# A change to a kernel

A Trainium2 kernel in raw Bass. Each change is traced through the code before it is run; then its result is given, and at the end why.

## The inputs

From the reference program:

~~~python
D_MODEL = 1024
BATCH = 1
SEQ = 512
DEPTH = 2
GRID_W = 64
CTX_LEN = 256
HEAD_DIM = 64
NORM_EPS = 1e-6
POOL_WIDTH = D_MODEL // 4
POOL_WINDOWS = (2, 4, 8, 16)
POOL_GROUP = POOL_WIDTH // 4
GLA_WIDTH = D_MODEL // 4
GLA_DK = 64
GLA_DV = 64
GLA_HEADS = GLA_WIDTH // GLA_DV
GLA_GATE_RANK = 16
GLA_GATE_NORM = 16.0
GLA_CHUNK = 64
ATTN_WIDTH = D_MODEL // 2
ATTN_Q_HEADS = ATTN_WIDTH // HEAD_DIM
ATTN_KV_HEADS = ATTN_Q_HEADS // 4
ATTN_KV_WIDTH = ATTN_KV_HEADS * HEAD_DIM
Q_BLOCK = 128
ROPE_THETA = 10000.0
MLP_HIDDEN = 4 * D_MODEL
IN_SIZES = (POOL_WIDTH,
            GLA_HEADS * GLA_DK, GLA_HEADS * GLA_DK,
            GLA_WIDTH, GLA_WIDTH,
            GLA_GATE_RANK, GLA_GATE_RANK,
            ATTN_WIDTH, ATTN_KV_WIDTH, ATTN_KV_WIDTH)
IN_WIDTH = sum(IN_SIZES)
MIX_WIDTH = POOL_WIDTH + GLA_WIDTH + ATTN_WIDTH
DEPTH_2 = 1
SSM_EXPAND = 2
SSM_D_INNER = SSM_EXPAND * D_MODEL
SSM_HEAD_DIM = 64
SSM_N_HEADS = SSM_D_INNER // SSM_HEAD_DIM
CONV_K = 4
def setup_inputs(seed=0):
    out = dict(first_inputs(seed))
    for name, value in second_inputs(seed + 1).items():
        if name != "x":
            out[name + "_2"] = value
    return out
def setup_inputs(seed=0):
    import zlib
    import numpy as np
    out = dict(_drawn_inputs(seed))
    spreads = {}
    factors = {'b_gate': 3.379,
     'g_gla': 3.49,
     'g_q': 8.0,
     'g_k': 8.0,
     'norm_mix_post_2': 2.725,
     'ssm_D_2': 7.011}
    for name, (base, spread) in spreads.items():
        noise = np.random.default_rng([zlib.crc32(name.encode()), seed]).standard_normal(out[name].shape)
        drawn = base * np.exp(spread * noise) if base else spread * noise
        out[name] = __import__('jax').numpy.asarray(drawn.astype(out[name].dtype))
    for name, factor in factors.items():
        out[name] = (out[name] * factor).astype(out[name].dtype)
    return out
~~~

## The kernel

This version passes the check below. Parts that the changes do not touch are left out, as marked.

~~~python
from contextlib import ExitStack
import numpy as np
import concourse.bass as bass
from concourse import mybir
P = 128
D = 1024
KT = D // P
HALF = 512
CTX_TILES, LAT_TILES = 2, 4
TILES = CTX_TILES + LAT_TILES
CTX = CTX_TILES * P
LAT = LAT_TILES * P
TOK = TILES * P
HEADS_Q, HEADS_KV, HD = 8, 2, 64
# ... lines 15 to 26 left out
class Stage:
    def __init__(self, core, name):
        self.core, self.nc, self.name = core, core.nc, name
        self.held = ExitStack()
        self.sems, self.first = [], []
    def __enter__(self):
        return self
    def sem(self, what, at=1):
        s = self.nc.alloc_semaphore(f"{self.name}_{what}")
        self.sems.append(s)
        self.first.append(at)
        return s
    def sb(self, what, shape, dt=F32):
        return self.held.enter_context(self.nc.sbuf_tensor(f"{self.name}_{what}", shape, dt))
# ... lines 41 to 48 left out
        self.core.spent = self.sems
# ... lines 50 to 54 left out
        self.eng, self.sem, self.n, self.base = eng, sem, 0, 0
# ... lines 56 to 67 left out
class Pair:
# ... lines 69 to 72 left out
    def rows(self, first, count, at):
        return Pair(*(x[:, bass.ds(first, count), at].rearrange("p a n -> p (a n)") for x in (self.hi, self.lo)))
# ... lines 75 to 80 left out
class Ring:
# ... lines 82 to 90 left out
        self.before = 0
        self.streams = streams
        self.at = 0
    def shape(self, n):
        _, _, per, count = self.streams[n]
# ... lines 96 to 102 left out
        _, src, _, _ = self.streams[n]
        ap = src[bass.ds(index, 1)].rearrange("a p n -> p (a n)")
        sp.dma_start(self.raw[slot][:], ap).then_inc(self.loaded[slot], 16)
    def first(self, sp, n, before=0):
        if n < len(self.streams):
            slots = self.shape(n)[2]
            held = self.shape(n - 1)[2] if n else 0
# ... lines 110 to 113 left out
    def stream(self, sp, name, beside=None):
        n = self.at
        assert self.streams[n][0] == name
        per, count, slots, _ = self.shape(n)
# ... lines 118 to 139 left out
        per, count, _, _ = self.shape(self.at)
# ... lines 141 to 143 left out
        per, _, slots, pairs = self.shape(self.at)
# ... lines 145 to 161 left out
        per, _, _, pairs = self.shape(self.at)
# ... lines 163 to 165 left out
        _, _, slots, pairs = self.shape(self.at)
# ... lines 167 to 172 left out
        _, _, slots, pairs = self.shape(self.at)
# ... lines 174 to 179 left out
        per, count, _, _ = self.shape(self.at)
# ... lines 181 to 196 left out
        per, count, slots, _ = self.shape(self.at)
# ... lines 198 to 203 left out
def setup(c, a, ctx):
    nc = c.nc
    def sb(name, shape, dt=F32):
        return ctx.enter_context(nc.sbuf_tensor(name, shape, dt))
    c.ps = ctx.enter_context(nc.psum_tensor("banks", [P, 8, HALF], F32))
# ... lines 209 to 212 left out
    c.after = c.const[:, 3 * P:4 * P]
# ... lines 214 to 218 left out
    c.eps = c.const[:, 20 * P:20 * P + 1]
# ... lines 220 to 231 left out
    with Stage(c, "setup") as st:
        loads = st.sem("loads")
# ... lines 234 to 254 left out
        self.c, self.rows = c, st.sb("mod_rows", [4, 2, HALF])
        self.rows_ready, self.cols_full, self.cols_read = (st.sem(x) for x in ("mod_rows_ready", "mod_cols_full", "mod_cols_read"))
    def slab(self, pe, i, u, m, before=0):
# ... lines 258 to 269 left out
    def columns(self, pe, g, before=0):
# ... lines 271 to 280 left out
    def cols_out(self, dve, g, at, before=0):
# ... lines 282 to 293 left out
    def __init__(self, c, st, src, groups, passes=1):
# ... lines 295 to 301 left out
    def load(self, sp, i, j, last=True):
# ... lines 303 to 342 left out
def modulation_start(c, name, a, vectors):
    nc, ring = c.nc, c.ring
    with Stage(c, name) as st:
# ... lines 346 to 349 left out
        x_loads, turned, placed, squared, added, cleared = (st.sem(x) for x in ("x_loads", "turned", "placed", "squared", "added", "cleared"))
# ... lines 351 to 417 left out
class Vectors:
    def __init__(self, c, st, parts, bias, gains):
        self.c, self.parts, self.bias, self.gains, self.made = c, parts, bias, gains, st.sem("vectors_made")
    def make(self, dve):
# ... lines 422 to 424 left out
        nc.vector.tensor_tensor(c.mod[:, m0:m1].rearrange("p m k v -> p (m k) v"),
                                c.raw[:, 16 * m0:16 * m1].rearrange("p (m v) -> p m v", v=2),
                                self.bias[:, KT * m0:KT * m1].unsqueeze(2).to_broadcast([P, n, 2]), ALU.add).then_inc(self.made, 1)
# ... lines 428 to 438 left out
class Norm:
    def __init__(self, c, st, n, first, hl=None, hc=None, diag=None):
        self.c, self.n, self.first, self.both = c, n, first, first == 0
# ... lines 442 to 470 left out
    def on_scalar(self, act):
        c, nc, n = self.c, self.c.nc, self.n
        act.wait_ge(self.sums, 2)
        nc.scalar.activation(self.root[:, self.first:], c.ps[:, 7, CTX + self.first:CTX + TILES], ACT.Sqrt, bias=c.eps, scale=1.0 / D).then_inc(self.root_ready, 1)
# ... lines 475 to 480 left out
    def on_vector(self, dve):
        c, nc, n, first = self.c, self.c.nc, self.n, self.first
        wide = [P, self.count, P]
        dve.wait_ge(self.root_ready, 2)
        nc.vector.reciprocal(self.rec[:, first:], self.root[:, first:]).then_inc(self.rec_ready, 1)
# ... lines 486 to 488 left out
        def scale(k):
# ... lines 490 to 510 left out
def final_norm_apply(c, name, a, vectors):
    nc = c.nc
    first = CTX_TILES
    s = slice(first, TILES)
    with Stage(c, name) as st:
# ... lines 516 to 522 left out
        T4, sb, sem = LAT_TILES, st.sb, st.sem
        ws = sb("ws", [P, KT, 64])
        ws_pair = sbuf_pair(st.held.enter_context, nc, f"{name}_ws_pair", [P, KT, 64])
        rows = sb("rows", [64, LAT])
        bias = sb("bias", [P, NH])
# ... lines 528 to 531 left out
        loads, ws_split, full, turned, taken, summed, soft, ready, cums, chain = (sem(x) for x in
# ... lines 533 to 535 left out
        with st.block() as block:
            @block.sync
            def _(sp):
                sp.dma_start(ws[:], a["w_rates"]).then_inc(loads, 16)
                sp.dma_start(bias[:, 0:SSM_H], a["ssm_dt_bias_2"].to_broadcast([P, SSM_H])).then_inc(loads, 16)
                sp.dma_start(bias[:, SSM_H:], a["gdn_dt_bias_2"].to_broadcast([P, GDN_H])).then_inc(loads, 16)
                sp.dma_start(alog[:, 0:SSM_H], a["ssm_A_log_2"].to_broadcast([P, SSM_H])).then_inc(loads, 16)
                sp.dma_start(alog[:, SSM_H:], a["gdn_A_log_2"].to_broadcast([P, GDN_H])).then_inc(loads, 16)
                sp.dma_start(R[:, R_SKIP, :, 0:SSM_H], a["ssm_D_2"].unsqueeze(1).to_broadcast([P, T4, SSM_H])).then_inc(loads, 16)
# ... lines 545 to 569 left out
            def _(act):
                act.wait_ge(loads, 97)
                nc.scalar.activation(ws_pair.hi[:], ws[:], ACT.Copy).then_inc(ws_split, 1)
                nc.scalar.activation(alog[:], alog[:], ACT.Exp).then_inc(taken, 1)
                act.wait_ge(sums, 2)
                nc.scalar.activation(root[:, s], c.ps[:, 0, s], ACT.Sqrt, bias=c.eps, scale=1.0 / D).then_inc(root_ready, 1)
                act.wait_ge(step, 3)
                nc.scalar.activation(small[:, 2, s], small[:, 1, s], ACT.Sqrt, bias=c.eps, scale=1.0 / D).then_inc(root_ready, 1)
                for k in range(KT):
                    act.wait_ge(scaled, k + 2)
                    nc.scalar.activation(c.hT.hi[:, k, :], hl[:, k % 2, :], ACT.Identity, bias=c.mod[:, 0, k, 0:1]).then_inc(rounded, 1)
                act.wait_ge(full, 2)
                nc.scalar.activation(rows[:], c.ps[0:64, 1, :], ACT.Copy).then_inc(taken, 1)
# ... lines 583 to 585 left out
                nc.scalar.activation(e[:], raw_all[:, :, 32:48], ACT.Exp, scale=-1.0).then_inc(taken, 1)
# ... lines 587 to 589 left out
                nc.scalar.activation(v[:], v[:], ACT.Exp, scale=-1.0).then_inc(soft, 1)
                act.wait_ge(soft, 3)
                nc.scalar.activation(v[:], v[:], ACT.Ln, bias=1.0).then_inc(soft, 1)
                for n, k in enumerate((R_IN, R_OUT, R_LAST)):
                    act.wait_ge(cums, n + 2)
                    nc.scalar.activation(R[:, k], c.ps[:, 5 + n, 0:T4 * NH].rearrange("p (t n) -> p t n", t=T4), ACT.Exp).then_inc(soft, 1)
            @block.vector
            def _(dve):
# ... lines 598 to 600 left out
                nc.vector.tensor_tensor(ws_pair.lo[:], ws[:], ws_pair.hi[:].bitcast(F32), ALU.subtract).then_inc(ws_split, 1)
                nc.vector.tensor_tensor(gg[:], g, c.gain[:, 0, :, 0], ALU.mult)
                dve.wait_ge(root_ready, 2)
                nc.vector.reciprocal(rec[:, s], root[:, s]).then_inc(rec_ready, 1)
# ... lines 605 to 609 left out
                nc.vector.reciprocal(small[:, 3, s], small[:, 2, s]).then_inc(step, 1)
# ... lines 611 to 617 left out
                def scale(k):
# ... lines 619 to 623 left out
                scale(0)
                for k in range(KT):
                    if k + 1 < KT:
                        scale(k + 1)
                    dve.wait_ge(rounded, k + 2)
                    nc.vector.scalar_tensor_tensor(out=c.hT.lo[:, k, :], in0=hl[:, k % 2, :], scalar=c.mod[:, 0, k, 0:1],
                                                   in1=c.hT.hi[:, k, :].bitcast(F32), op0=ALU.add, op1=ALU.subtract).then_inc(split, 1)
# ... lines 631 to 638 left out
                nc.vector.tensor_tensor(u[:, :, 0:SSM_H], raw_all[:, :, 0:SSM_H], bias[:, 0:SSM_H].unsqueeze(1).to_broadcast([P, T4, SSM_H]), ALU.add)
                nc.vector.tensor_tensor(u[:, :, SSM_H:], raw_all[:, :, 48:64], bias[:, SSM_H:].unsqueeze(1).to_broadcast([P, T4, GDN_H]), ALU.add).then_inc(summed, 1)
# ... lines 641 to 647 left out
                link(nc.vector.reciprocal(R[:, R_STEP, :, SSM_H:], e[:]))
# ... lines 649 to 651 left out
def rows_product(c, pe, lhs, tiles, i, u0, kslabs, full, read, read_first, mods=None):
    nc, ring = c.nc, c.ring
    for j in range(kslabs):
        w, freed = ring.slab(pe, i, u0 + j)
        for n, (t, c0) in enumerate(tiles):
# ... lines 657 to 667 left out
def projection(c, name, l, a, cond, at, vectors, vectors_next):
    nc, ring = c.nc, c.ring
    lat, ctx = list(range(CTX_TILES, TILES)), list(range(CTX_TILES))
# ... lines 671 to 676 left out
    def read_first(g, n):
        held = [h for h in range(g) if n < len(groups[h])]
        return read_before[held[-1]] + n + 2 if held else None
    with Stage(c, name) as st:
        ring.hold_pairs(st, ahead=True)
        wr = st.sb("wr", [P, KT, 32])
# ... lines 683 to 688 stand in the diff
        mods = VectorSums(c, st, a[f"s_vec_{name}"], 8)
        norm = Norm(c, st, 0, 0, mods.acc[:, 0], mods.acc[:, 1, 0].rearrange("p (a f) -> p a f", a=2))
        with st.block() as block:
            @block.sync
            def _(sp):
# ... lines 694 to 699 stand in the diff
                ring.stream(sp, name, beside)
            @block.tensor
            def _(pe):
# ... lines 703 to 720 left out
                pe.wait_ge(qk_read_dve, 5 - ctx_from)
                for g in range(3):
# ... lines 723 to 728 stand in the diff
                norm.on_scalar(act)
                for u in range(16):
                    piece = u
                    if piece < 4:
                        ring.wait_used(act, 0, u)
                        nc.scalar.activation(c.gqk[:, piece, CTX:], c.ps[:, 2 * (piece % 3), :], ACT.Copy,
                                             scale=HD ** -0.5 if piece < 2 else 1.0).then_inc(qk_read, 1)
                    elif piece % 4 == 3:
                        g = piece // 4 - 1
                        for n, (t, c0) in enumerate(groups[g]):
# ... lines 739 to 746 left out
                    if u == 3:
                        act.wait_ge(r_done, 2)
                        nc.scalar.activation(c.rT[0:32, CTX:], c.ps[0:32, 2, :], ACT.Copy).then_inc(qk_read, 1)
                        nc.scalar.activation(c.rT[0:32, 0:CTX], c.ps[0:32, 3, 0:CTX], ACT.Copy).then_inc(qk_read, 1)
                act.wait_ge(read, sum(len(x) for x in groups) + 1)
                act.wait_ge(qk_read, 7)
            @block.gpsimd
            def _(pool):
# ... lines 755 to 760 stand in the diff
                nc.vector.memset(c.rT[32:33, :], 1.0).then_inc(row_set, 1)
                dve.wait_ge(wr_loaded, 17)
                nc.vector.tensor_copy(wr_pair.hi[:], wr[:]).then_inc(wr_split, 1)
                dve.wait_ge(wr_split, 2)
                nc.vector.tensor_tensor(wr_pair.lo[:], wr[:], wr_pair.hi[:].bitcast(F32), ALU.subtract).then_inc(wr_split, 1)
                for u in range(4):
                    if u >= ctx_from:
                        ring.wait_used(dve, 0, u)
                        nc.vector.tensor_scalar(c.gqk[:, u, 0:CTX], c.ps[:, 2 * (u % 3) + 1, 0:CTX],
                                                HD ** -0.5 if u < 2 else 1.0, None, ALU.mult).then_inc(qk_read_dve, 1)
# ... lines 771 to 783 left out
def gla(c, name, l, a, first):
    nc = c.nc
    C = TILES
    s0 = first * P
    nb = C - first
    parts = [(t, min(4, C - t)) for t in range(first, C, 4)]
# ... lines 790 to 796 stand in the diff
        Q = qd[:, 0:2, :].rearrange("p d n -> p (d n)").rearrange("p (b a t f) -> p b a t f", b=2, a=2, f=64)
        r1, r2, r3 = (sb(x, [P, C * 512]) for x in ("r1", "r2", "r3"))
        t0_ = r1[:].rearrange("p (t n) -> p t n", t=C)
# ... lines 800 to 805 left out
        S = r3[:, 0:5 * 512].rearrange("p (c d f) -> p c d f", c=5, d=4)
# ... lines 807 to 810 left out
        st_ = sb("st", [P, 3, C * GLA_H])
        grow = sb("grow", [P, 64])
        loads, cleared, logits, exps, la_ready, b_full, b_ready = (sem(x) for x in
            ("loads", "cleared", "logits", "exps", "la_ready", "b_full", "b_ready"))
# ... lines 815 to 820 left out
        nqk = 10
        bands = sb("bands", [P, 5, 4, P])
        wp = sb("wp", [P, 2, P])
        rope = sb("rope", [P, 2, LAT_TILES, 32])
        m_ = [sb(f"m{n}", [P, TOK]) for n in range(2)]
# ... lines 826 to 831 stand in the diff
            qk_sq = [(x[:, first:], r3[:, 0:4 * nqk * HD], qk_stat[:, 0, first * nqk:]),
                     (x[:, 0:first, kv0:], r2[:, 0:first * (nqk * HD - kv0)],
                      qk_stat[:, 0, 0:first * nqk].rearrange("p (t h) -> p t h", h=nqk)[:, :, HEADS_Q:])]
        else:
            qk_sq = [(x[:, 0:4], r3[:, 0:4 * nqk * HD], qk_stat[:, 0, 0:4 * nqk]), (x[:, 4:6], r2[:, 0:2 * nqk * HD], qk_stat[:, 0, 4 * nqk:])]
        pool_spans = [(CTX_TILES, C), (0, CTX_TILES)][:1 if first else 2]
        pool_cols = [slice(CTX, TOK), slice(0, CTX)][:1 if first else 2]
        U = len(pool_cols)
# ... lines 840 to 845 stand in the diff
            return [0, 1, 2, 3, 4, 5] if d == 0 else [1, 0, 5, 4, 3, 2]
# ... lines 847 to 856 stand in the diff
                sp.dma_start(g_qk[:, 8:10, :], a["g_k"][l:l + 1, :].unsqueeze(1).to_broadcast([P, 2, HD])).then_inc(qk_loads, 16)
                sp.dma_start(rope[:], a["rope"].rearrange("p (s t f) -> p s t f", s=2, t=LAT_TILES)).then_inc(qk_loads, 16)
# ... lines 859 to 863 left out
            def _(pe):
                def pool_means(pair):
# ... lines 866 to 869 left out
                    for n, (t0, t1) in enumerate(pool_spans):
                        for gg_ in range(2):
                            g = 2 * pair + gg_
                            for t in range(t0, t1):
                                same = 0 if t == t0 else 2 if t == t1 - 1 else 1
                                terms = [(t, same)] + [(t - 1, 3)] * (t > t0) + [(t + 1, 4)] * (t < t1 - 1)
                                for e, (src, kind) in enumerate(terms):
# ... lines 877 to 880 left out
                def pool_mix(pair):
                    pe.wait_ge(wp_loads, 16 * 4 + 1)
                    pe.wait_ge(moved, 2 * U + 1)
                    if pair:
# ... lines 885 to 893 stand in the diff
                    for dp in range(4):
                        last = nc.tensor.matmul(c.ps[:, t, dp * P:(dp + 1) * P], la[:, t, dp * P:(dp + 1) * P],
# ... lines 896 to 905 left out
                for lev in range(1, 2 * LEVELS + 1):
# ... lines 907 to 909 left out
                    for j, (t0, count) in enumerate(parts):
# ... lines 911 to 934 left out
                for t in range(first, C):
                    for p_ in range(2):
# ... lines 937 to 942 left out
                        for e, (x, y) in enumerate(terms):
# ... lines 944 to 951 left out
            def _(act):
                def pool_moved(pair):
                    for n, s in enumerate(pool_cols):
                        act.wait_ge(means, U * pair + n + 2)
                        nc.scalar.activation(m_[pair][:, s], c.ps[:, 6 + n, 0:s.stop - s.start], ACT.Copy).then_inc(moved, 1)
                def pool_out(pair):
                    for n, s in enumerate(pool_cols):
# ... lines 959 to 975 stand in the diff
                    nc.scalar.activation(bT[:, :, t * P:(t + 1) * P], c.ps[:, t, :].rearrange("p (d f) -> p d f", d=4), ACT.Copy).then_inc(b_ready, 1)
                act.wait_ge(b_ready, C + 1)
                for lev in range(1, 2 * LEVELS + 1):
                    act.wait_ge(diff, lev + 1)
# ... lines 980 to 985 stand in the diff
                nc.scalar.activation(qd[:], bT[:], ACT.Exp).then_inc(decays, 1)
                for t in range(C):
                    for dp in range(4):
                        col = t * P + last_col[dp // 2]
                        last = nc.scalar.activation(kd[:, dp, t * P:(t + 1) * P], bT[:, dp, t * P:(t + 1) * P], ACT.Exp,
                                                    scale=-1.0, bias=bT[:, dp, col:col + 1])
                    last.then_inc(decays, 1)
                for d in range(2):
                    bl = bT[:, 2 * d:2 * d + 2, :].rearrange("p d (t f) -> p d t f", f=P)[:, :, :, last_col[d]]
                    nc.scalar.activation(ebl[:, 2 * d:2 * d + 2, :], bl, ACT.Exp).then_inc(decays, 1)
# ... lines 996 to 1002 left out
                nc.scalar.activation(sq[:, first * 256:], r2[:, first * 256:C * 256], ACT.Square).then_inc(o_sq, 1)
                nc.scalar.activation(gg[:, first:], c.tok[:, first:, C_GG:C_GG + 256].rearrange("p t (h e) -> p t h e", h=4), ACT.Silu).then_inc(o_sq, 1)
                act.wait_ge(gated, 2)
# ... lines 1006 to 1011 stand in the diff
                    blk = lambda x: x[:, :, s0:].rearrange("p a (b f) -> p a b f", f=2 * m)
# ... lines 1013 to 1016 left out
                    for pr in range(2):
                        lo, hi = b_[:, pr, :, 0:m], b_[:, pr, :, m:2 * m]
                        ref = b_[:, pr, :, edge:edge + 1].to_broadcast(list(lo.shape))
                        if d == 0:
                            nc.gpsimd.tensor_tensor(E_[:, pr, :, 0:m], ref, lo, ALU.subtract)
                            last = nc.gpsimd.tensor_tensor(E_[:, pr, :, m:2 * m], hi, ref, ALU.subtract)
                        else:
# ... lines 1024 to 1037 stand in the diff
                              for j in range(2))
                    nc.vector.tensor_tensor(rot[:, 0], x1, sn, ALU.mult)
# ... lines 1040 to 1049 stand in the diff
                        sq_ = sq_.rearrange("p (t h e) -> p t h e", t=first, e=HD)
# ... lines 1051 to 1073 stand in the diff
                    ch0 = first + 2 * (n // 2)
                    nc.vector.tensor_tensor(A[:, ch0:ch0 + 2, :, n % 2].rearrange("p t a f -> p (t a) f"), c.ps[:, n, :].rearrange("p (h f) -> p h f", h=4),
                                            c.ident.unsqueeze(1).to_broadcast([P, 4, P]), ALU.mult).then_inc(own_read, 1)
                def decayed(lev):
# ... lines 1078 to 1083 left out
                    if lev > 2:
                        dve.wait_ge(a_full, (lev - 2) * M + 1)
# ... lines 1086 to 1097 stand in the diff
                    for j, (t0, count) in enumerate(parts):
                        dve.wait_ge(a_full, (lev - 1) * M + j + 2)
# ... lines 1100 to 1117 left out
                rotate(4)
                rotate(5)
# ... lines 1120 to 1140 left out
                dve.wait_ge(o_sq, 2)
                nc.vector.tensor_reduce(st_[:, 0, 4 * first:], sq[:, first * 256:].rearrange("p (n e) -> p n e", e=64), AX, ALU.add).then_inc(gated, 1)
# ... lines 1143 to 1148 stand in the diff
                                             gg[:, first:].rearrange("p t h e -> p (t h) e"), ALU.mult))
                link(nc.vector.tensor_tensor(c.tok[:, first:, 0:256].rearrange("p t (h e) -> p t h e", h=4), o[:, first:],
                                             grow[:].unsqueeze(1).unsqueeze(1).to_broadcast([P, C - first, 4, 64]), ALU.mult))
def attention(c, name, l, a, update_ctx):
    nc = c.nc
    first = 0 if update_ctx else CTX_TILES
    C = TILES
    units = [((h,), t) for t in range(CTX_TILES, C) for h in range(HEADS_Q)]
    if update_ctx:
        lat, ctx = units, [((4 * g + odd, 4 * g + 2 + odd), t) for t in range(CTX_TILES) for g in range(2) for odd in range(2)]
        units = [u for n in range(len(ctx) // 2) for u in lat[8 * n:8 * n + 8] + ctx[2 * n:2 * n + 2]]
    prep = [(t, "keys") for t in range(C)] + [(t, "heads") for t in range(first, C)]
    with Stage(c, name) as st:
        sb, sem = st.sb, st.sem
        kdup = sb("kdup", [P, C, 2 * HEADS_KV, HD])
        qs = sbuf_pair(st.held.enter_context, nc, f"{name}_qs", [P, HEADS_Q // 2, (C - first) * P])
        ks = sbuf_pair(st.held.enter_context, nc, f"{name}_ks", [P, HEADS_KV, TOK])
        vs = sb("vs", [P, C, HEADS_KV, HD + 1])
# ... lines 1167 to 1173 left out
        def keys(t):
            return CTX_TILES if t < CTX_TILES else TILES
        def wide_before(n):
            return sum(1 for _, t in units[:n] if keys(t) > 4)
        def outs_before(n):
            return sum(len(heads) for heads, _ in units[:n])
        def blocks(n):
            heads, t = units[n]
            return [(j, s) for j in range(len(heads)) for s in range(keys(t))]
# ... lines 1183 to 1189 left out
        with st.block() as block:
            @block.scalar
            def _(act):
                for n, (t, what) in enumerate(prep):
                    src, pair = prepared(n)
                    act.wait_ge(turned, n + 2)
                    nc.scalar.activation(pair.hi, src, ACT.Copy, scale=1.0 if what == "keys" else HD ** -0.5).then_inc(rounded, 1)
                def exp(n):
# ... lines 1198 to 1201 left out
                    for j in range(len(units[n][0])):
                        last = nc.scalar.activation(p_[:, n % 2, j * w:(j + 1) * w], scored_in(n)[:, j * w:(j + 1) * w], ACT.Exp, bias=sm[:, 0, n, j:j + 1])
# ... lines 1204 to 1217 left out
            def _(dve):
# ... lines 1219 to 1222 left out
                nc.vector.tensor_copy(vs[:, :, :, 0:HD], c.tok[:, :, C_AV:C_AV + P].rearrange("p t (g e) -> p t g e", g=HEADS_KV)).then_inc(v_ready, 1)
                for n, (t, what) in enumerate(prep):
                    src, pair = prepared(n)
                    dve.wait_ge(rounded, n + 2)
                    nc.vector.scalar_tensor_tensor(out=pair.lo, in0=src, scalar=1.0 if what == "keys" else HD ** -0.5,
                                                   in1=pair.hi.bitcast(F32), op0=ALU.mult, op1=ALU.subtract).then_inc(split, 1)
                def row_max(n):
                    dve.wait_ge(scored, n // 2 + 2)
                    heads = len(units[n][0])
                    nc.vector.tensor_reduce(sm[:, 0, n, 0:heads], scored_in(n).rearrange("p (j f) -> p j f", j=heads), AX, ALU.max, negate=True).then_inc(maxed, 1)
                def unit_out(n):
                    heads, t = units[n]
                    dve.wait_ge(o_full, n + 2)
                    for j, h in enumerate(heads):
                        col = 256 + (HD + 1) * j
                        nc.vector.reciprocal(sm[:, 1, n, j:j + 1], c.ps[:, 5 + 2 * (n % 2), col + HD:col + HD + 1]).then_inc(inverted, 1)
# ... lines 1239 to 1261 left out
            def _(pe):
# ... lines 1263 to 1272 left out
                def scores(m):
                    heads, t = units[2 * m]
# ... lines 1275 to 1285 left out
                def weighted(n):
                    heads, t = units[n]
# ... lines 1288 to 1311 left out
def turn_heads(c, name, first):
    nc = c.nc
    with Stage(c, name) as st:
# ... lines 1315 to 1321 left out
        with st.block() as block:
# ... lines 1323 to 1339 left out
            def _(dve):
                for n, (k, t0, t1) in enumerate(units):
                    dve.wait_ge(placed, n + 2)
                    nc.vector.tensor_tensor(c.mix.lo[:, 2 + k, t0 * P:t1 * P], source(n), c.mix.hi[:, 2 + k, t0 * P:t1 * P].bitcast(F32),
                                            ALU.subtract).then_inc(split, 1)
# ... lines 1345 to 1350 left out
        last = product3(nc, c.ps[:, b, :], w[:, k * P:(k + 1) * P], x[:, k, lat], k == 0, k == KT - 1)
# ... lines 1352 to 1355 left out
def out_product(c, name, first):
# ... lines 1357 to 1359 left out
    with Stage(c, name) as st:
        ring.hold_pairs(st)
        sq = st.sb("sq", [P, 2, TOK])
        read, squared, added, cleared = (st.sem(x) for x in ("read", "squared", "added", "cleared"))
        with st.block() as block:
# ... lines 1365 to 1389 left out
            def _(dve):
# ... lines 1391 to 1394 left out
                nc.vector.memset(c.acc, 0.0).then_inc(cleared, 1)
                dve.wait_ge(cleared, 2)
# ... lines 1397 to 1409 left out
def post_product(c, name, y):
    nc, ring = c.nc, c.ring
    with Stage(c, name) as st:
        ring.hold_pairs(st)
        sq = st.sb("sq", [P, 2, LAT])
        placed, squared, added, cleared = (st.sem(x) for x in ("placed", "squared", "added", "cleared"))
        with st.block() as block:
# ... lines 1417 to 1427 left out
            def _(act):
                ring.round_first(act, 0)
                for j in range(8):
# ... lines 1431 to 1434 left out
                    nc.scalar.activation(sq[:, j % 2, :], c.ps[:, j % 4, :], ACT.Square).then_inc(squared, 1)
# ... lines 1436 to 1441 left out
            def _(dve):
                nc.vector.memset(c.acc, 0.0).then_inc(cleared, 1)
                dve.wait_ge(cleared, 2)
# ... lines 1445 to 1450 left out
def post_residual(c, name, m, y, post, out=None):
    nc = c.nc
    s = slice(CTX_TILES, TILES)
    with Stage(c, name) as st:
# ... lines 1455 to 1457 left out
        if out is None:
            sq = st.sb("sq", [P, 2, LAT])
            squared, added, cleared = st.sem("squared"), st.sem("added"), st.sem("cleared")
        else:
            rows = st.sb("rows", [P, 2, LAT_TILES, HALF])
            turned, placed, stored = st.sem("turned"), st.sem("placed"), st.sem("stored")
        with st.block() as block:
# ... lines 1465 to 1480 left out
            def _(act):
                act.wait_ge(sums, 2)
                nc.scalar.activation(root[:, s], c.ps[:, 0, s], ACT.Sqrt, bias=c.eps, scale=1.0 / D).then_inc(root_ready, 1)
                for k in range(KT):
                    if out is None:
# ... lines 1486 to 1488 left out
                        nc.scalar.activation(sq[:, k % 2, :], c.xl[:, k, :], ACT.Square).then_inc(squared, 1)
# ... lines 1490 to 1493 left out
            if out is not None:
                @block.sync
                def _(sp):
                    o = out.rearrange("a (t p) d -> p (a t) d", p=P)
                    for h in range(2):
                        sp.wait_ge(placed, 4 * h + 5)
                        sp.dma_start(o[:, :, h * HALF:(h + 1) * HALF], rows[:, h]).then_inc(stored, 16)
                    sp.wait_ge(stored, 33)
            @block.vector
            def _(dve):
                nc.vector.tensor_tensor(gate[:], c.mod[:, m, :, 0], post, ALU.mult)
                dve.wait_ge(root_ready, 2)
                nc.vector.reciprocal(rec[:, s], root[:, s]).then_inc(rec_ready, 1)
# ... lines 1507 to 1509 left out
                if out is None:
                    nc.vector.memset(c.acc, 0.0).then_inc(cleared, 1)
                    dve.wait_ge(cleared, 2)
# ... lines 1513 to 1528 left out
def mlp(c, name, first, vec=None, groups=0, vec_at=0, final=False, y=None):
# ... lines 1530 to 1534 left out
    with Stage(c, name) as st:
        ring.hold_pairs(st, ahead=final)
# ... lines 1537 to 1541 left out
        squared, hid_rounded, rel, hid_ready, cleared = (st.sem(s) for s in ("squared", "hid_rounded", "rel", "hid_ready", "cleared"))
# ... lines 1543 to 1551 left out
        with st.block() as block:
# ... lines 1553 to 1594 left out
            def _(act):
                def one_pass(i, last_pass):
# ... lines 1597 to 1599 left out
                    for u in range(8):
# ... lines 1601 to 1610 left out
                        nc.scalar.activation(hid.hi[:, u, :], tmp[:, u % 2, :], ACT.Square).then_inc(hid_rounded, 1)
                    for u in range(8, 16):
                        ring.round_next(act, i, u)
                        if last_pass:
# ... lines 1615 to 1625 left out
                            if final:
                                last = nc.scalar.activation(tmp[:, j % 2, :], c.xl[:, j, :], ACT.Square,
                                                            scale=c.cols[:, COLS["g_final"][0] + j:COLS["g_final"][0] + j + 1])
# ... lines 1629 to 1637 left out
            def _(dve):
# ... lines 1639 to 1644 left out
                def one_pass(i, last_pass):
                    for u in range(8):
# ... lines 1647 to 1650 left out
                        nc.vector.tensor_tensor(hid.lo[:, u, :], sq[:, u % 2, :], hid.hi[:, u, :].bitcast(F32), ALU.subtract).then_inc(hid_ready, 1)
# ... lines 1652 to 1678 left out
                nc.vector.memset(sq[:, 0, 0:2], 0.0).then_inc(cleared, 1)
                dve.wait_ge(cleared, 2)
# ... lines 1681 to 1688 left out
def first_layer(c, a, l, update_ctx):
    first = 0 if update_ctx else CTX_TILES
    nc = c.nc
    bias = c.small(l, "b_mod")
    gains = [(0, c.small(l, "g_mix")), (1, c.small(l, "g_mlp"))]
    c.cond, c.hT_at = 0, 0
    pair = lambda held, what: sbuf_pair(held.enter_context, nc, f"{what}{l}", [P, KT, TOK])
    with ExitStack() as held:
# ... lines 1697 to 1702 stand in the diff
        with ExitStack() as inner:
            c.hT = pair(inner, "hT")
            projection(c, f"proj{l}", l, a, l, 32 if l == 0 else 0, None if l == 0 else ((0, 6), bias, gains),
                       ((2, 6), bias, gains[1:]) if l == 0 else None)
# ... lines 1707 to 1713 left out
    with ExitStack() as held:
        c.hT = pair(held, "hT_mlp")
# ... lines 1716 to 1718 left out
NH = SSM_H + GDN_H
# ... lines 1720 to 1725 left out
        last = product3(nc, c.ps[:, 6 + u % 2, :], w[:, k * P:(k + 1) * P], c.hT[:, k, :], k == 0, k == KT - 1)
# ... lines 1727 to 1738 left out
        last = product3(nc, c.ps[:, 6 + t // 2, at:at + 256], c.hT[:, k, t * P:(t + 1) * P],
                        ring.pair(4 + k // 4)[:, (k % 4) * 256:(k % 4 + 1) * 256], k == 0, k == KT - 1)
# ... lines 1741 to 1794 left out
def ssm(c, name, a, ysT):
    nc, ring = c.nc, c.ring
    T4, PER = LAT_TILES, 26
    with Stage(c, name) as st:
        ring.hold_pairs(st, ahead=True)
        sb, sem = st.sb, st.sem
# ... lines 1801 to 1811 left out
        S = sb("S", [P, 4, 256])
# ... lines 1813 to 1822 left out
        with st.block() as block:
# ... lines 1824 to 1897 left out
            def _(act):
                def takes(i, u):
                    scan_takes(c, act, i, u, took, z_full, conv_done, gated, xin, zs)
                def silu(g, j):
                    act.wait_ge(conv_done, g * 4 + j + 2)
                    nc.scalar.activation(sil[:, j, :], acc[:, j % 2, :], ACT.Silu, bias=par[:, 16 + j:17 + j]).then_inc(sil_ready, 1)
                def scan(g, part):
# ... lines 1905 to 1908 left out
                    if part == 1:
                        for ch in range(T4):
                            act.wait_ge(dec_full, g * 4 + ch + 2)
                            nc.scalar.activation(dec[:, ch].rearrange("p h f -> p (h f)"), c.ps[:, ch, :], ACT.Exp).then_inc(dec_ready, 1)
# ... lines 1913 to 1917 left out
                    if part == 4:
                        for ch in range(T4):
# ... lines 1920 to 1922 left out
                            nc.scalar.activation(sq[:], y[:, ch, :], ACT.Square, accum_out=stat[:, 0, ch:ch + 1]).then_inc(y_sq, 1)
                        act.wait_ge(y_sq, g * 4 + 5)
                        nc.scalar.activation(stat[:, 1, :], stat[:, 0, :], ACT.Sqrt, bias=c.eps, scale=1.0 / 256).then_inc(root, 1)
                    if part == 5:
                        for j in range(2):
                            act.wait_ge(yt_full, g * 2 + j + 2)
                            nc.scalar.activation(ysT[:, bass.ds(g * 2 + j, 1), :].rearrange("p a f -> p (a f)"), c.ps[:, j, :], ACT.Copy,
                                                 scale=c.small(0, "ssm_norm_w_2")[:, bass.ds(g * 2 + j, 1)]).then_inc(placed, 1)
# ... lines 1931 to 1996 left out
def gdn(c, name, a, ogT):
    nc, ring = c.nc, c.ring
    T4, PER = LAT_TILES, 32
    with Stage(c, name) as st:
        ring.hold_pairs(st, ahead=True)
        sb, sem = st.sb, st.sem
# ... lines 2003 to 2020 left out
        S = sb("S", [P, 2, 256])
# ... lines 2022 to 2044 left out
        with st.block() as block:
# ... lines 2046 to 2171 left out
            def _(act):
# ... lines 2173 to 2183 left out
                def scan(g, part):
# ... lines 2185 to 2190 left out
                    if part == 1:
# ... lines 2192 to 2196 left out
                        for j in range(2):
                            act.wait_ge(sums, g * 2 + j + 2)
                            nc.scalar.activation(roots[:, j, :], c.ps[:, j, 0:T4], ACT.Sqrt, bias=c.eps if j else c.eps_k,
                                                 scale=1.0 if j else float(P)).then_inc(qk_root, 1)
# ... lines 2201 to 2219 left out
                    if part == 5:
                        for j in range(2):
                            act.wait_ge(yt_full, g * 2 + j + 2)
                            nc.scalar.activation(ogT[:, bass.ds(g * 2 + j, 1), :].rearrange("p a f -> p (a f)"), c.ps[:, j, :], ACT.Copy,
                                                 scale=c.small(0, "gdn_norm_w_2")).then_inc(placed, 1)
# ... lines 2225 to 2355 left out
        ring.hold_pairs(st, ahead=True)
# ... lines 2357 to 2440 left out
    first = CTX_TILES
# ... lines 2442 to 2464 left out
COLS = {}
# ... lines 2466 to 2495 left out
def _constants():
# ... lines 2497 to 2500 left out
    eps = np.zeros((P, 2), np.float32)
# ... lines 2502 to 2521 left out
def _layout(i):
# ... lines 2523 to 2539 left out
    bias = _columns(i["ssm_conv_b_2"])
# ... lines 2541 to 2558 left out
    z_ssm, xs, B, C, dt, q, k, v, z_gdn, ba, g_ssm, g_gdn = np.split(
        w, np.cumsum([2048, 2048, 1024, 1024, 32, 1024, 1024, 2048, 2048, 32, 1024]), axis=1)
# ... lines 2561 to 2587 left out
~~~

## The check

Each version is built for the chip and then run in the instruction-level simulator with its race detector on. The run must end, and the outputs must be finite and agree with the reference within bounds. A version can fail by a data race, a semaphore race, a deadlock, NaN or inf, wrong values, a read of memory that it has not written, or a refusal by the build. The simulator fills memory that was never written with NaN and refuses most reads of bytes that still belong to an earlier tile. The race detector takes semaphore waits and drains, with what follows from them, as order. Queue order serves between TensorE's matmuls and transposes, except in the row-tile case below; on another engine it does not order a compute instruction's write after an earlier compute instruction's read, whatever the distance. It also counts as data races, when nothing orders them, two engines on one PSUM bank and 32-partition quadrant, reads included; two matmuls from different row tiles of one tiling mode into one bank and quadrant; and two Pool instructions in which different Q7 cores both read or both write the same 16 partitions, the cores being counted from each operand's start partition. A wait on an engine's compute instruction covers its earlier compute instructions. Most reads of SBUF or PSUM bytes last written under another tensor's name are refused, padding included.

## Change 1, to the kernel above

~~~diff
--- before.py
+++ after.py
@@ -683,6 +683,7 @@
         wr_pair = sbuf_pair(st.held.enter_context, nc, f"{name}_wr_pair", [P, KT, 32])
         wr_loaded, full, read, qk_read, r_done = (st.sem(x) for x in ("wr_loaded", "full", "read", "qk_read", "r_done"))
         qk_read_dve, row_set, wr_split = st.sem("qk_read_dve"), st.sem("row_set"), st.sem("wr_split")
+        wg_cleared, wg_loaded = st.sem("wg_cleared"), st.sem("wg_loaded")
         c.cond = cond
         vectors = Vectors(c, st, *vectors) if vectors else None
         vectors_next = Vectors(c, st, *vectors_next) if vectors_next else None
@@ -694,6 +695,10 @@
                 sp.dma_start(wr[:], a["w_r"][l]).then_inc(wr_loaded, 16)
                 for j in range(2):
                     mods.load(sp, 0, j)
+                sp.wait_ge(wg_cleared, 2)
+                sp.dma_start(c.wg[0:16, 0:256], a["w_gate"][l, 0]).then_inc(wg_loaded, 16)
+                sp.dma_start(c.wg[16:32, 256:512], a["w_gate"][l, 1]).then_inc(wg_loaded, 16)
+                sp.dma_start(c.wg[32:33, :], a["b_gate"][l:l + 1].rearrange("a d n -> a (d n)")).then_inc(wg_loaded, 16)
                 def beside(i, u, last):
                     for j in (2 * u + 2, 2 * u + 3):
                         mods.load(sp, 0, j)
@@ -723,6 +728,7 @@
                     rows_product(c, pe, lambda k, t: c.hT[:, k, t * P:(t + 1) * P], groups[g], 0, 4 + 4 * g, 4,
                                  full, read, [read_first(g, n) for n in range(len(groups[g]))], mods)
                 mods.columns(pe, 0, 7)
+                pe.wait_ge(wg_loaded, 49)
             @block.scalar
             def _(act):
                 ring.round_first(act, 0)
@@ -755,6 +761,7 @@
                 ring.split_all(pool)
             @block.vector
             def _(dve):
+                nc.vector.memset(c.wg[:], 0.0).then_inc(wg_cleared, 1)
                 if vectors:
                     vectors.make(dve)
                 norm.on_vector(dve)
@@ -790,7 +797,6 @@
     M = len(parts)
     with Stage(c, name) as st:
         sb, sem = st.sb, st.sem
-        wg = sb("wg", [33, 512])
         bT = sb("bT", [P, 4, TOK])
         A = sb("A", [P, C, 2, 2, P])
         qd = sb("qd", [P, 4, TOK])
@@ -826,6 +832,7 @@
         g_qk = sb("g_qk", [P, nqk, HD])
         qk_stat = sb("qk_stat", [P, 3, C * nqk])
         rot = sb("rot", [P, 2, nqk, 2, 16])
+        warm = sb("warm", [P, 1])
         x = c.tok[:, :, C_AQ:C_AQ + nqk * HD]
         kv0 = HEADS_Q * HD
         if first:
@@ -840,6 +847,8 @@
         pool_loads, wp_loads, qk_loads, wp_cleared, means, moved, mixed, pooled = (sem(n) for n in
             ("pool_loads", "wp_loads", "qk_loads", "wp_cleared", "means", "moved", "mixed", "pooled"))
         qk_squared, qk_summed, qk_root = (sem(n) for n in ("qk_squared", "qk_summed", "qk_root"))
+        qk_scaled, qk_inverse, qk_turned = (sem(n) for n in ("qk_scaled", "qk_inverse", "qk_turned"))
+        qk_order = list(range(CTX_TILES, C)) + list(range(CTX_TILES))
         def filled(lev, j, h):
             return 2 * ((lev - 1) * M + j) + h
         def order(d):
@@ -847,10 +856,6 @@
         with st.block() as block:
             @block.sync
             def _(sp):
-                sp.wait_ge(cleared, 2)
-                sp.dma_start(wg[0:16, 0:256], a["w_gate"][l, 0]).then_inc(loads, 16)
-                sp.dma_start(wg[16:32, 256:512], a["w_gate"][l, 1]).then_inc(loads, 16)
-                sp.dma_start(wg[32:33, :], a["b_gate"][l:l + 1].rearrange("a d n -> a (d n)")).then_inc(loads, 16)
                 sp.dma_start(grow[:], a["g_gla"][l:l + 1, :].to_broadcast([P, 64])).then_inc(loads, 16)
                 sp.dma_start(bands[:], a["band"].rearrange("p (k g f) -> p k g f", k=5, g=4)).then_inc(pool_loads, 16)
                 sp.dma_start(g_qk[:, 0:8, :], a["g_q"][l:l + 1, :].unsqueeze(1).to_broadcast([P, 8, HD])).then_inc(qk_loads, 16)
@@ -885,9 +890,8 @@
                         pe.wait_ge(pooled, U + 1)
                     for n, s in enumerate(pool_cols):
                         nc.tensor.matmul(c.ps[:, 6 + n, 0:s.stop - s.start], wp[:, pair, :], m_[pair][:, s], start=True, stop=True).then_inc(mixed, 1)
-                pe.wait_ge(loads, 65)
                 for t in range(C):
-                    nc.tensor.matmul(c.ps[:, t, :], c.rT[0:33, t * P:(t + 1) * P], wg[:], start=True, stop=True).then_inc(logits, 1)
+                    nc.tensor.matmul(c.ps[:, t, :], c.rT[0:33, t * P:(t + 1) * P], c.wg[:], start=True, stop=True).then_inc(logits, 1)
                 pool_means(0)
                 for t in range(C):
                     pe.wait_ge(la_ready, t + 2)
@@ -959,17 +963,16 @@
                         act.wait_ge(mixed, U * pair + n + 2)
                         nc.scalar.activation(c.pooled[:, pair, s], c.ps[:, 6 + n, 0:s.stop - s.start], ACT.Copy,
                                              scale=c.small(l, "s_pool")[:, pair:pair + 1]).then_inc(pooled, 1)
-                for rows, sq_, _ in qk_sq:
-                    nc.scalar.activation(sq_.rearrange("p (t n) -> p t n", t=rows.shape[1]), rows, ACT.Square).then_inc(qk_squared, 1)
+                nc.scalar.activation(warm[:], c.eps, ACT.Exp)
                 for t in range(C):
                     act.wait_ge(logits, t + 2)
                     nc.scalar.activation(t0_[:, t, :], c.ps[:, t, :], ACT.Abs).then_inc(exps, 1)
-                act.wait_ge(qk_summed, 3)
-                nc.scalar.activation(qk_stat[:, 1, :], qk_stat[:, 0, :], ACT.Sqrt, bias=c.eps, scale=1.0 / HD).then_inc(qk_root, 1)
                 act.wait_ge(exps, C + 1)
                 nc.scalar.activation(t0_, t0_, ACT.Exp, scale=-1.0).then_inc(exps, 1)
                 act.wait_ge(exps, C + 2)
-                nc.scalar.activation(t0_, t0_, ACT.Ln, bias=1.0).then_inc(exps, 1)
+                for t in range(C):
+                    nc.scalar.activation(t0_[:, t, :], t0_[:, t, :], ACT.Ln, bias=1.0).then_inc(exps, 1)
+                nc.scalar.activation(warm[:], c.eps, ACT.Exp)
                 pool_moved(0)
                 for t in range(C):
                     act.wait_ge(b_full, t + 2)
@@ -980,6 +983,9 @@
                     nc.scalar.activation(E[:, lev % 2, :, s0:], E[:, lev % 2, :, s0:], ACT.Exp).then_inc(ee, 1)
                     if lev == 1:
                         pool_moved(1)
+                    if lev == 3:
+                        act.wait_ge(qk_summed, 3)
+                        nc.scalar.activation(qk_stat[:, 1, :], qk_stat[:, 0, :], ACT.Sqrt, bias=c.eps, scale=1.0 / HD).then_inc(qk_root, 1)
                     if lev in (5, 8):
                         pool_out(lev // 3 - 1)
                 act.wait_ge(a_full, 2 * LEVELS * M + 1)
@@ -1006,6 +1012,11 @@
                 nc.scalar.activation(st_[:, 1, 4 * first:], st_[:, 0, 4 * first:], ACT.Sqrt, bias=c.eps, scale=1.0 / 64).then_inc(o_root, 1)
             @block.gpsimd
             def _(pool):
+                rows = lambda t: x[:, t].rearrange("p (h e) -> p h e", e=HD)[:, HEADS_Q if t < first else 0:]
+                pool.wait_ge(qk_squared, 3)
+                pool.wait_ge(qk_loads, 49)
+                for t in qk_order:
+                    nc.gpsimd.tensor_tensor(rows(t), rows(t), g_qk[:, nqk - rows(t).shape[1]:], ALU.mult).then_inc(qk_scaled, 1)
                 pool.wait_ge(b_ready, C + 1)
                 for lev in range(1, 2 * LEVELS + 1):
                     d, m = (lev - 1) // LEVELS, 1 << ((lev - 1) % LEVELS)
@@ -1024,14 +1035,19 @@
                             nc.gpsimd.tensor_tensor(E_[:, pr, :, 0:m], lo, ref, ALU.subtract)
                             last = nc.gpsimd.tensor_tensor(E_[:, pr, :, m:2 * m], ref, hi, ALU.subtract)
                     last.then_inc(diff, 1)
+                pool.wait_ge(qk_inverse, 2)
+                for n, t in enumerate(qk_order):
+                    pool.wait_ge(qk_turned, min(n, 3) + 2)
+                    pool.wait_ge(qk_scaled, n + 2)
+                    scale = qk_stat[:, 2, (t + 1) * nqk - rows(t).shape[1]:(t + 1) * nqk]
+                    nc.gpsimd.tensor_tensor(rows(t), rows(t), scale.unsqueeze(2).to_broadcast(list(rows(t).shape)), ALU.mult)
             @block.vector
             def _(dve):
                 link = Chain(dve, step)
-                nc.vector.memset(wg[:], 0.0).then_inc(cleared, 1)
                 nc.vector.memset(wp[:], 0.0).then_inc(wp_cleared, 1)
-                h0 = lambda t: HEADS_Q if t < first else 0
-                heads = lambda t: x[:, t].rearrange("p (h e) -> p h e", e=HD)[:, h0(t):]
                 def rotate(t):
+                    dve.wait_ge(qk_scaled, t)
+                    dve.wait_ge(qk_turned, t - 1)
                     xv = x[:, t].rearrange("p (h r s f) -> p h r s f", h=nqk, r=2, s=2)
                     x1, x2 = xv[:, :, :, 0, :], xv[:, :, :, 1, :]
                     cs, sn = (rope[:, j, t - CTX_TILES, :].rearrange("p (r f) -> p r f", r=2).unsqueeze(1).to_broadcast([P, nqk, 2, 16])
@@ -1040,10 +1056,12 @@
                     link(nc.vector.tensor_tensor(rot[:, 1], x2, sn, ALU.mult))
                     nc.vector.tensor_tensor(x1, x1, cs, ALU.mult)
                     link(nc.vector.tensor_tensor(x2, x2, cs, ALU.mult))
-                    nc.vector.tensor_tensor(x1, x1, rot[:, 1], ALU.subtract)
-                    link(nc.vector.tensor_tensor(x2, x2, rot[:, 0], ALU.add))
+                    link(nc.vector.tensor_tensor(x1, x1, rot[:, 1], ALU.subtract))
+                    nc.vector.tensor_tensor(x2, x2, rot[:, 0], ALU.add).then_inc(qk_turned, 1)
                 if first:
                     link(nc.vector.memset(qk_stat[:, 0, 0:first * nqk], 1.0))
+                for rows, sq_, _ in qk_sq:
+                    nc.vector.tensor_tensor(sq_.rearrange("p (t n) -> p t n", t=rows.shape[1]), rows, rows, ALU.mult).then_inc(qk_squared, 1)
                 for n, (rows, sq_, sums) in enumerate(qk_sq):
                     dve.wait_ge(qk_squared, n + 2)
                     if len(sums.shape) == 3:
@@ -1051,23 +1069,15 @@
                     else:
                         sq_ = sq_.rearrange("p (n e) -> p n e", e=HD)
                     nc.vector.tensor_reduce(sums, sq_, AX, ALU.add).then_inc(qk_summed, 1)
-                dve.wait_ge(qk_root, 2)
-                link(nc.vector.reciprocal(qk_stat[:, 2, :], qk_stat[:, 1, :]))
+                dve.wait_ge(qk_summed, 3)
                 for t in range(C):
-                    last = nc.vector.tensor_tensor(heads(t), heads(t), qk_stat[:, 2, t * nqk + h0(t):(t + 1) * nqk].unsqueeze(2).to_broadcast([P, nqk - h0(t), HD]), ALU.mult)
-                link(last)
-                dve.wait_ge(qk_loads, 49)
-                for t in range(C):
-                    last = nc.vector.tensor_tensor(heads(t), heads(t), g_qk[:, h0(t):], ALU.mult)
-                link(last)
-                rotate(2)
-                dve.wait_ge(exps, C + 3)
-                for t in range(C):
+                    dve.wait_ge(exps, C + 3 + t)
                     link(nc.vector.scalar_tensor_tensor(out=la[:, t, :], in0=c.ps[:, t, :], scalar=0.0, in1=t0_[:, t, :],
                                                         op0=ALU.min, op1=ALU.subtract))
                     nc.vector.tensor_scalar(la[:, t, :], la[:, t, :], 1.0 / 16, None, ALU.mult).then_inc(la_ready, 1)
                 dve.wait_ge(la_ready, C + 1)
                 nc.vector.memset(F, 0.0).then_inc(cleared, 1)
+                rotate(2)
                 rotate(3)
                 for n in range(nb):
                     dve.wait_ge(own_full, n + 2)
@@ -1086,12 +1096,15 @@
                     nc.vector.tensor_tensor(F_[:, :, :, keys], k_[:, :, :, keys], E_[:, :, :, keys], ALU.mult)
                     to = Q[:, lev % 2, :, first:, :].rearrange("p a t f -> p a (t f)").rearrange("p a (b m) -> p a b m", m=m)
                     nc.vector.tensor_tensor(to, q_[:, :, :, queries], E_[:, :, :, queries], ALU.mult).then_inc(level_ready, 1)
-                dve.wait_ge(cleared, 3)
+                dve.wait_ge(cleared, 2)
                 decayed(1)
                 dve.wait_ge(own_read, nb + 1)
                 for lev in range(1, 2 * LEVELS + 1):
                     if lev < 2 * LEVELS:
                         decayed(lev + 1)
+                    if lev == 4:
+                        dve.wait_ge(qk_root, 2)
+                        nc.vector.reciprocal(qk_stat[:, 2, :], qk_stat[:, 1, :]).then_inc(qk_inverse, 1)
                     d, m = (lev - 1) // LEVELS, 1 << ((lev - 1) % LEVELS)
                     second = lambda x: x.rearrange("p e (b two m) -> p e b two m", two=2, m=m)[:, :, :, 1 - d, :]
                     mask = second((c.mask_f if d == 0 else c.mask_b)[:, (lev - 1) % LEVELS:(lev - 1) % LEVELS + 1, :]).bitcast(U32)
@@ -1143,6 +1156,7 @@
                 dve.wait_ge(o_root, 2)
                 link(nc.vector.reciprocal(st_[:, 2, 4 * first:], st_[:, 1, 4 * first:]))
                 dve.wait_ge(o_sq, 3)
+                dve.wait_ge(loads, 17)
                 link(nc.vector.tensor_tensor(o[:, first:].rearrange("p t h e -> p (t h) e"), o[:, first:].rearrange("p t h e -> p (t h) e"),
                                              st_[:, 2, 4 * first:].unsqueeze(2).to_broadcast([P, (C - first) * 4, 64]), ALU.mult))
                 link(nc.vector.tensor_tensor(o[:, first:].rearrange("p t h e -> p (t h) e"), o[:, first:].rearrange("p t h e -> p (t h) e"),
@@ -1697,6 +1711,7 @@
         c.tok = held.enter_context(nc.sbuf_tensor(f"tok{l}", [P, TILES, 1536], F32))
         c.gqk = held.enter_context(nc.sbuf_tensor(f"gqk{l}", [P, 4, TOK], F32))
         c.rT = held.enter_context(nc.sbuf_tensor(f"rT{l}", [33, TOK], F32))
+        c.wg = held.enter_context(nc.sbuf_tensor(f"wg{l}", [33, 512], F32))
         c.pooled = held.enter_context(nc.sbuf_tensor(f"pooled{l}", [P, 2, TOK], F32))
         if l == 0:
             modulation_start(c, "mod0", a, ((0, 2), bias, gains[:1]))
~~~

### Trace

1. The diff in order:
   - projection: semaphores `wg_cleared`, `wg_loaded`; three DMAs into `c.wg` on SP; PE ends with `wait_ge(wg_loaded, 49)`; DVE opens with a memset of `c.wg`.
   - gla declarations: local `wg` goes, `warm` [P,1] comes; `qk_scaled`, `qk_inverse`, `qk_turned`, `qk_order`.
   - gla SP: a wait and three loads go. PE: `loads` wait goes, matmul reads `c.wg`.
   - gla ACT: squares go to DVE, two `warm` Exps, Ln split per tile, q/k Sqrt moves to level 3.
   - gla Pool: gain multiply at the start, inverse-norm multiply at the end.
   - gla DVE: `rotate` gains waits; squares added; la loop waits per tile; `cleared` target 3 becomes 2; reciprocal at level 4; `loads` wait 17.
   - first_layer: `wg{l}` [33,512] allocated for the layer.

2. Gate weights. Are the bytes of `c.wg` written before the matmul reads them? Semaphores start at 1 (`at=1`). The memset lifts `wg_cleared` to 2, SP waits for 2, then three DMAs lift `wg_loaded` to 1+48 = 49, and PE waits for 49 inside projection. Rows 0:16 and 16:32 get their half, row 32 the bias, the rest zero. The later PE matmul in gla follows its own wait. The memset is DVE's first instruction and waits on nothing, so SP cannot stall there. No two DMAs' completions need telling apart, since only the full 49 is waited for.

3. Removed `pe.wait_ge(loads, 65)` also covered `grow`. `loads` now receives one DMA: 1+16 = 17. DVE waits for 17 before the `grow` multiply. That is the only printed reader.

4. `cleared`. The memset of `wg` used to give 2 and that of `F` 3. Now only `F` increments it, to 2, and `dve.wait_ge(cleared, 2)` matches. SP's wait on `cleared` is deleted. Consistent on the printed lines.

5. `exps` with C = 6. Six Abs give 7, Exp waits for 7 and gives 8, six Ln give 9 to 14. DVE waits C+3+t: t=0 is 9, t=3 is 12, t=5 is 14. ACT increments in its order, and value 9+t means Ln of tile t is done. The Ln is preceded by `wait_ge(exps, 8)`, so the in-place read follows the full Exp. Bank t: Abs of it finished long before, PE writes it again only after `la_ready` t+2. Could ACT and DVE share a bank here? Ln touches SBUF only, and the moved means use banks 6 and 7, while la uses 0 to 5. No conflict.

6. `warm` is written twice by ACT. Is that an unordered pair? The first Exp precedes the Abs, and ACT waits for `exps` 7 and 8 before the second; a wait on an engine's compute instruction covers its earlier compute instructions. The buffer is never read, and `c.eps` is a constant column already used as bias. Closed.

7. Squares on DVE. `qk_sq` has two entries in both branches, so `qk_squared` goes 1 to 3. The reductions wait for 2 and 3; the Pool waits for 3 before it overwrites `x`. Shapes: [P,4,640] into 2560 columns of `r3` (3072 available), and [P,2,640] or [P,2,128] into `r2`. Do later users of those columns overtake the reductions? DVE waits `qk_summed` 3 before its first la write, and PE, ACT and Pool work on later contents follows `la_ready`. The `memset` of unused statistic columns is linked before the reductions.

8. Pool gain multiply. It waits `qk_loads` 49, and three 16s over 1 are printed. `rows(t)` has 10 heads, or the last 2 for t below `first`; `g_qk[:, nqk-10:]` or `[:, 8:]` matches. All operands start at partition 0, so each core stays in its own partitions. GpSimd touches SBUF only here, as the Trainium skill's GPSIMD page requires (no PSUM access).

9. `rotate(t)` against `qk_scaled`. `qk_order` is 2,3,4,5,0,1; tile 2 is the first increment, value 2; tile 5 value 5. `dve.wait_ge(qk_scaled, t)` matches exactly. `rope` has no wait of its own in `rotate`, but the Pool waited for `qk_loads` before incrementing `qk_scaled`, so order follows. `rot` reuse: rotate(3) waits `qk_turned` 2, rotate(5) waits 4, the completion of the preceding rotation. Inside, the last add reads `rot[:,0]` and `x2`, both before linked waits. The VectorE page warns that DVE queue order does not make a read-after-write safe; here a wait stands between each such pair.

10. Pool final multiply. Tile 2 (n=0) waits `qk_turned` 2 and `qk_scaled` 2; tile 5 (n=3) waits 5 and 5; tiles 0 and 1 wait 5, then 6 and 7. Final values 5 and 7 are thus waited for. `scale` columns: t=0 with `first` = 2 gives 8:10, with all heads 0:10. `qk_inverse` 2 comes from DVE. Mathematically the gain, the rotation and the per-head inverse norm are reordered, but the gain still precedes the rotation, and the norm is a scalar per head, so the product is equal.

11. Deadlock? ACT's level 3 waits `qk_summed`, reached before la. DVE's level 4 waits `qk_root` after `decayed(5)`; ACT issues the Sqrt before its level 4 work, so the exponential for level 5 comes later than the Sqrt and needs only Pool's `diff`. Pool's wait for `qk_inverse` follows all its levels. rotate(4) and rotate(5) on DVE do not need Pool's tail. No cycle in the printed waits.

12. Does the Pool's last multiply, which has no increment, finish before attention reads `c.tok`? The stage's closing lines are left out. Explicit last waits elsewhere, such as `act.wait_ge(qk_read, 7)`, serve counts that end in a clear, so they do not show that the block end leaves work unfinished. This remains the open point.

13. Space: `wg` grows the layer's held set by 2048 bytes outside gla; the total cannot be formed.

14. Every count and operand in the printed lines agrees, so a pass is forecast. The riskiest new access is the Pool's in-place scaling of `x` beside DVE's rotations; `pool.wait_ge(qk_turned, min(n, 3) + 2)` closes it. The remaining doubt is the unincremented tail of step 12, a race if the block end gave no drain.

Verdict before the run: it passes the check (chance of passing: 77 in 100).

### Result

The version failed with a data race.

~~~text
RaceCondition: Single-core race (core 0)
READ(tok0) without proper synchronization with prior op WRITE(tok0) which is Pool instruction #93, but this READ is only synchronized with Pool instructions through #92.
Prior Instruction I-2932 :  PL TensorTensor wait:S[gla0_qk_scaled]>=2 out=[dt.float32@tok0_set+3840:[[9216, 128], [1, 640]]] in=[dt.float32@tok0_set+3840:[[9216, 128], [1, 640]], dt.float32@gla0_qk_stat_set+140:[[180, 128], [1, 10], [0, 64]]] op=AluOpType.mult 
Current Instruction I-3664 : DVE TensorCopy out=[dt.float32@attn0_kdup_set:[[1536, 128], [256, 6], [1, 64]]] in=[dt.float32@tok0_set+1280:[[9216, 128], [1536, 6], [1, 64]]] 
~~~

## Trying a fix

Step 12 left exactly this open. Pool #93 is tile 2's final multiply in `tok0`; attention's `kdup` copy is ordered only through #92, so the block end supplies no completion wait. All six multiplies need counting: `qk_inverse`, already awaited there, can serve, ending at `C + 2`.

~~~diff
--- before.py
+++ after.py
@@ -1041,5 +1041,6 @@
                     pool.wait_ge(qk_scaled, n + 2)
                     scale = qk_stat[:, 2, (t + 1) * nqk - rows(t).shape[1]:(t + 1) * nqk]
-                    nc.gpsimd.tensor_tensor(rows(t), rows(t), scale.unsqueeze(2).to_broadcast(list(rows(t).shape)), ALU.mult)
+                    nc.gpsimd.tensor_tensor(rows(t), rows(t), scale.unsqueeze(2).to_broadcast(list(rows(t).shape)), ALU.mult).then_inc(qk_inverse, 1)
+                pool.wait_ge(qk_inverse, C + 2)
             @block.vector
             def _(dve):
~~~

`qk_inverse` starts at 1, DVE's reciprocal gives 2 and six multiplies give 8, which is `C + 2`. The new increments follow Pool's only earlier wait on it, so that wait cannot race. Pool now leaves the stage after its writes, and attention follows. No memory or semaphore is added, and nothing in this stage waits on Pool's tail, so no cycle arises. The remaining risk is a later fault, perhaps in layer 1, hidden by this stop. Chance of passing: 88 in 100.

The patched version passed the check.

The run confirms the cause and the order that step 12 lacked; the patched version was not run on a chip. The patch cures the fault and keeps every part of the change. It gives up only the Pool's early leave: the engine now stays until its six in-place multiplies finish. A closing wait for `C + 2` on DVE in `gla` would be another place (not run). The try's "All six multiplies need counting" asks too much: by the check's rule a wait on an engine's compute instruction covers its earlier compute instructions, so one increment on the last multiply, with a wait for it, would do (not run). The lines of the block end are left out, so that attention on every engine follows Pool's closing wait rests on the passing run.

## Why change 1 failed

The check's rule decides the case: between two engines only waits and drains, with what follows from them, give order, and the stage boundary did not cover the unsignalled tail. Before the change these multiplies ran on DVE, and `link(last)` closed them. On a chip the hazard is real: the Trainium skill's GPSIMD page says completion gates only what waits on the semaphore. Timing may hide it there (not run).

The trace in hindsight. Step 12 stood at the right place, "the Pool's last multiply, which has no increment", and then left it open. It set aside the closing waits as serving "counts that end in a clear". Even if they do serve a clear, that gives no order to a write without an increment. `act.wait_ge(qk_read, 7)` and `sp.wait_ge(stored, 33)` end their engine's work with a wait for completions of its own, and the change's own `pe.wait_ge(wg_loaded, 49)` ends PE's with a wait for the last of SP's gate loads. The diff deletes `link(last)`, and step 1 lists no wait lost with it. The patched version adds a closing wait of this kind on the Pool.

Step 14 then named the in-place scaling beside the rotations as the riskiest access. `qk_turned` orders only the start of that scaling, not its end. The counts in steps 2, 3, 5 and 9 recount correctly.

To carry over. When work at the end of a stage touches a buffer that the next stage uses, and at least one of the two writes it, find what orders the work before that use: an increment with a wait that covers it, or a drain. A stage boundary should not be credited with that order unless a printed line gives it.
